# A change to a kernel

A Trainium2 kernel in raw Bass. Each change is traced through the code before it is run; then its result is given, and at the end why.

## The inputs

From the reference program:

~~~python
D_MODEL = 1024
BATCH = 1
SEQ = 256
DEPTH = 1
CONV_CH = 512
CONV_WIDTH = 31
N_HEADS = 8
HEAD_DIM = 64
ATTN_W = N_HEADS * HEAD_DIM
MOBA_BLOCK = 256
MOBA_TOPK = 3
Q_CHUNK = 128
N_EXPERTS = 32
TOP_K = 4
D_FF = D_MODEL
SWIGLU_LIMIT = 7.0
SWIGLU_ALPHA = 1.702
MOE_ROWS = 256
N_IN = 2 * CONV_CH + 3 * ATTN_W + 2 * D_MODEL
EPS = 1e-6
kernel_name = "hybrid_conformer_moba_moe_block"
_drawn_inputs = setup_inputs
def setup_inputs(seed: int = 0) -> dict:
    key = jax.random.key(seed)
    ks = jax.random.split(key, 20)
    L, D, C, A, E, F = DEPTH, D_MODEL, CONV_CH, ATTN_W, N_EXPERTS, D_FF
    n = jax.random.normal
    f32 = jnp.float32
    return {
        "x": n(ks[0], (BATCH, SEQ, D), f32),
        "norm1_g": 1.0 + 0.01 * n(ks[1], (L, D), f32),
        "w_in": n(ks[2], (L, D, N_IN), f32) * D ** -0.5,
        "b_gates": 0.01 * n(ks[3], (L, 2 * D), f32),
        "conv_dw": n(ks[4], (L, CONV_WIDTH, C), f32) * CONV_WIDTH ** -0.5,
        "conv_dw_b": 0.01 * n(ks[5], (L, C), f32),
        "conv_ln_g": 1.0 + 0.01 * n(ks[6], (L, C), f32),
        "conv_ln_b": 0.01 * n(ks[7], (L, C), f32),
        "w_conv_out": n(ks[8], (L, C, D), f32) * C ** -0.5,
        "q_norm_g": 1.0 + 0.01 * n(ks[9], (L, HEAD_DIM), f32),
        "k_norm_g": 1.0 + 0.01 * n(ks[10], (L, HEAD_DIM), f32),
        "w_attn_out": n(ks[11], (L, A, D), f32) * A ** -0.5,
        "w_out": n(ks[12], (L, D, D), f32) * D ** -0.5,
        "norm2_g": 1.0 + 0.01 * n(ks[13], (L, D), f32),
        "w_router": n(ks[14], (L, D, E), f32) * D ** -0.5,
        "b_router": 0.01 * n(ks[15], (L, E), f32),
        "w_up_gate": n(ks[16], (L, E, D, 2 * F), f32) * D ** -0.5,
        "b_up_gate": 0.01 * n(ks[17], (L, E, 2 * F), f32),
        "w_down": n(ks[18], (L, E, F, D), f32) * F ** -0.5,
        "b_down": 0.01 * n(ks[19], (L, E, D), f32),
    }
def setup_inputs(seed=0):
    import zlib
    import numpy as np
    out = dict(_drawn_inputs(seed))
    spreads = {}
    factors = {'norm1_g': 2.987,
     'b_gates': 8.0,
     'conv_dw_b': 8.72,
     'conv_ln_g': 68.217,
     'conv_ln_b': 76.35,
     'q_norm_g': 22.674,
     'k_norm_g': 8.0,
     'b_router': 10.332,
     'b_up_gate': 25.768,
     'b_down': 95.153,
     'norm2_g': 12.052}
    for name, (base, spread) in spreads.items():
        noise = np.random.default_rng([zlib.crc32(name.encode()), seed]).standard_normal(out[name].shape)
        drawn = base * np.exp(spread * noise) if base else spread * noise
        out[name] = __import__('jax').numpy.asarray(drawn.astype(out[name].dtype))
    for name, factor in factors.items():
        out[name] = (out[name] * factor).astype(out[name].dtype)
    return out
~~~

## The kernel

This version passes the check below. Parts that the changes do not touch are left out, as marked.

~~~python
import concourse.bass as bass
from concourse import mybir
from contextlib import ExitStack
F32 = mybir.dt.float32
F32R = mybir.dt.float32r
I32 = mybir.dt.int32
U32 = mybir.dt.uint32
ALU = mybir.AluOpType
ACT = mybir.ActivationFunctionType
AX = mybir.AxisListType
P = 128
T = 256
MT = T // P
D = 1024
KD = D // P
CC = 512
KC = CC // P
TAPS = 31
HEADS = 8
HD = 64
E = 32
TOPK = 4
FF = 1024
# ... lines 24 to 26 left out
SLOTS = 64
MAX_TILES = T // SLOTS
ITEMS = TOPK * T // SLOTS + E + 1
T_FIRST, T_EXPERT, T_TILE = 0, E + 1, E + 1 + ITEMS
TABLE = T_TILE + ITEMS
GROUPS = 9
FAR = 1e30
def hybrid_block(nc, x, norm1_g, w_in, b_gates, conv_dw, conv_dw_b, conv_ln_g, conv_ln_b, w_conv_out,
# ... lines 35 to 37 left out
    with ctx:
        def sb(name, shape, dt=F32):
            return ctx.enter_context(nc.sbuf_tensor(name, shape, dt))
        def sem(name):
            return ctx.enter_context(nc.semaphore(name))
        def sb_placed(name, columns):
# ... lines 44 to 50 stand in the diff
        REG_H = sb("reg_h", [P, 2048])
        REG_U = sb("reg_u", [P, 2048])
        REG_E, E_AT = sb_placed("reg_e", 4096)
        REG_R = sb("reg_r", [P, 1152])
        slots = [REG_E[:, :], DOWN[:, 0:4096], DOWN[:, 4096:8192]]
        def part(name, at, column, n):
            return nc.alloc_sbuf_tensor_at(name, [P, n], F32R, offset=at + 4 * column)
        w_lo = [part("w_lo0", E_AT, 0, 4096), part("w_lo1", DOWN_AT, 0, 4096), part("w_lo2", DOWN_AT, 4096, 4096)]
# ... lines 59 to 67 stand in the diff
            return v.rearrange("p (a b) -> p a b", **kw) if kw else v
        gates = tmp(0, 4096, a=16)
        xn = tmp(0, 2048, a=MT)
        junk = tmp(2048, 1024)
        aT = tmp(4096, 1024, a=KC)
        hp = tmp(5120, KC * (T + TAPS - 1), a=KC)
# ... lines 74 to 88 stand in the diff
        mixT = uT
        u2T = uT
        u2 = REG_E[:, 0:2048].rearrange("p (m d) -> p m d", m=MT)
        bup = REG_E[:, 2048:3072]
# ... lines 93 to 104 stand in the diff
        hotg = REG_R[:, 640:896].rearrange("p (m s) -> p m s", m=MT)
        outs = UP_EVEN[:, 0:2048].rearrange("p (m d) -> p m d", m=MT)
        bdown = sb("bdown", [E, D])
        wr = sb("wr", [P, KD, E])
        ident = sb("ident", [P, P])
        tri = sb("tri", [P, P])
        ones = sb("ones", [P, P])
        iota = sb("iota", [P, T])
        par = sb("par", [P, 46])
        dwT = sb("dwT", [P, KC, TAPS])
        epst = sb("epst", [P, 1])
        st = sb("st", [P, 24])
# ... lines 117 to 122 left out
        brt = sb("brt", [P, E])
        lg = sb("lg", [P, MT, E])
        top = sb("top", [P, MT, 8])
        topi = sb("topi", [P, MT, 8], U32)
        topf = sb("topf", [P, MT, 8])
        gt4 = sb("gt4", [P, MT, TOPK])
        gate = sb("gate", [P, MT, E])
        msk = sb("msk", [P, MT, E])
        pos = sb("pos", [P, MT, E])
        tcol = sb("tcol", [E, 8])
# ... lines 133 to 137 left out
        bias_r = sb("bias_r", [P, 2, 512], F32R)
        sel = sb("sel", [P, P], F32R)
        ys = sb("ys", [P, 2, 512], F32R)
        hotT = sb("hotT", [P, MT, P], F32R)
        g1c, g2c = par[:, 0:8], par[:, 8:16]
        bgc, dwb, lng, lnb = par[:, 16:32], par[:, 32:36], par[:, 36:40], par[:, 40:44]
        qg, kg = par[:, 44:45], par[:, 45:46]
        bank = [ctx.enter_context(nc.psum_tensor(f"bank{i}", [P, 512], F32)) for i in range(8)]
        HG, HL, GA, YB = bank[0:4]
        S_BANKS, T_BANK, O_BANK = bank[4:6], bank[6], bank[7]
        acc = bank[4:8]
        par_in, small_in, bup_in, out_sem = [sem(n) for n in ("par_in", "small_in", "bup_in", "out_sem")]
        x_in = [sem(f"x_in{m}") for m in range(MT)]
        slot_in = [sem(f"slot_in{i}") for i in range(3)]
        g0_in = [sem(f"g0_in{c}") for c in range(4)]
# ... lines 153 to 158 stand in the diff
        bank_full = [sem(f"bank_full{i}") for i in range(4)]
        bank_free = [sem(f"bank_free{i}") for i in range(4)]
        pool_const, qk_scaled, p_scaled = sem("pool_const"), sem("qk_scaled"), sem("p_scaled")
        act_step, dve_step, pool_step = sem("act_step"), sem("dve_step"), sem("pool_step")
        xn_ready, uT_ready = sem("xn_ready"), sem("uT_ready")
        qkT_full, qkT_ready = sem("qkT_full"), sem("qkT_ready")
        ssx, qk_std, rqk_ready = sem("ssx"), sem("qk_std"), sem("rqk_ready")
# ... lines 166 to 168 left out
        cv_done, xc_ready, sqr_ready, std_ready, z_ready, sig_ready, cT_ready = [
            sem(n) for n in ("cv_done", "xc_ready", "sqr_ready", "std_ready", "z_ready", "sig_ready", "cT_ready")]
        gates_pre, gates_ready, mix_ready = [sem(n) for n in ("gates_pre", "gates_ready", "mix_ready")]
        ss2, std2, u2_ready, u2T_ready, v0_ready, expg, tab_ready, gTf, gT_ready, cum_ready = [
            sem(n) for n in ("ss2", "std2", "u2_ready", "u2T_ready", "v0_ready", "expg", "tab_ready", "gTf", "gT_ready", "cum_ready")]
        seeded = sem("seeded")
        bias_hi, bias_ready, cnt_ready, tiles_ready, ends_ready, past_ready = [
            sem(n) for n in ("bias_hi", "bias_ready", "cnt_ready", "tiles_ready", "ends_ready", "past_ready")]
        hot_ready, gathered, xt_ready, hotT_full, scattered, hotT_ready = [
            sem(n) for n in ("hot_ready", "gathered", "xt_ready", "hotT_full", "scattered", "hotT_ready")]
        up_done = [sem(f"up_done{c}") for c in range(KD)]
        down_done = [sem(f"down_done{c}") for c in range(4)]
        h_free, clip_ready, sigm_ready, act_ready, actT_full, actT_ready, y_high, y_ready, moe_step = [
            sem(n) for n in ("h_free", "clip_ready", "sigm_ready", "act_ready", "actT_full",
                             "actT_ready", "y_high", "y_ready", "moe_step")]
# ... lines 184 to 188 left out
        ATT_W, CONV_W, OUT_W = GROUPS, GROUPS + 1, GROUPS + 2
# ... lines 190 to 197 left out
        def w_parts(i):
            k = stream[i][1].shape[1]
            return [t[:, :].rearrange("p (k n) -> p k n", k=k) for t in (w_hi[i % 2], w_lo[i % 3])]
# ... lines 201 to 204 left out
            eng.wait_ge(slot_in[i % 3], 16 * (i // 3 + (1 if i % 3 else 0)))
        U_PAR = 0
        U_XT = 1
# ... lines 208 to 215 stand in the diff
        U_U2T = U_OUT + 4
        U_LOG = U_U2T + 4
        U_TAB = U_LOG + 1
        U_GT = U_TAB + 1
# ... lines 220 to 226 stand in the diff
            eng.wait_ge(bank_full[u % 4], u // 4 + 1)
        def freed(eng, u):
            eng.wait_ge(bank_free[u % 4], u // 4 + 1)
        def used(eng, i):
            full(eng, LAST_USE[i])
        @block.sync
        def _(sp):
# ... lines 234 to 240 left out
            def load_up(par_, c, e):
                sp.dma_start(up[par_][:, c, :], w_up_gate[e, c * P:(c + 1) * P, :]).then_inc(up_in[par_][c], 16)
            def load_down(c, e):
                sp.dma_start(down[:, 2 * c:2 * c + 2, :],
                             w_down[e, 2 * c * P:(2 * c + 2) * P, :].rearrange("(r p) n -> p r n", p=P)
                             ).then_inc(down_in[c], 16)
            for i, (src, dst) in enumerate(stream):
                if i >= 3:
                    used(sp, i - 3)
                if i == 0:
                    for c in range(4):
# ... lines 252 to 260 stand in the diff
            for c in range(4):
                load_up(1, c, 1)
# ... lines 263 to 278 stand in the diff
                    e = sp.snap(2 * pair + a)
                    first1 = sp.value_load(cum[0:1, bass.ds(e + (T_FIRST - 1), 1)], min_val=1, max_val=ITEMS - 1)
                    for c in range(KD):
# ... lines 282 to 311 left out
        def _(pool):
# ... lines 313 to 333 left out
            for q in range(4):
# ... lines 335 to 338 left out
                nc.gpsimd.memset(half_of[q * E:(q + 1) * E, c:c + SLOTS], 1.0).then_inc(pool_const, 1)
            pool.wait_ge(pool_const, 14)
            for i in range(1, len(stream)):
                hi, lo = w_parts(i)
                for b in range(2):
# ... lines 344 to 349 stand in the diff
            def step(ins):
                steps[0] += 1
                ins.then_inc(act_step, 1)
                act.wait_ge(act_step, steps[0])
# ... lines 354 to 409 left out
            for i in range(16):
# ... lines 411 to 419 left out
                if 0 <= h < HEADS:
                    act.wait_ge(nmx_ready, h + 1)
                    s = sc[h % 2]
                    nc.scalar.activation(s[:, 0:P], s[:, 0:P], ACT.Exp, bias=nmx[:, h % 2, 0:1], scale=HD ** -0.5,
# ... lines 424 to 432 stand in the diff
                    if h >= 2:
                        act.wait_ge(pv_done, h - 1)
# ... lines 435 to 452 stand in the diff
            for b in range(2):
                weights_high(OUT_W, b)
            for b in range(4):
                act.wait_ge(mix_ready, b + 1)
                if b == 0:
                    full(act, LAST_USE[GROUPS - 1])
                nc.scalar.activation(u_r[0][:, 2 * b:2 * b + 2, :], mixT[:, 2 * b:2 * b + 2, :], ACT.Identity).then_inc(mix_hi, 1)
# ... lines 460 to 477 stand in the diff
                act.wait_ge(clip_ready, n + 1)
                nc.scalar.activation(ACT_B, ACT_A, ACT.Sigmoid, scale=ALPHA).then_inc(sigm_ready, 1)
                act.wait_ge(actT_full, n + 1)
                nc.scalar.activation(actT, YB[:].rearrange("p (i s) -> p i s", i=4), ACT.Identity).then_inc(actT_ready, 1)
                act.wait_ge(down_done[3], n + 1)
                act.wait_ge(scattered, n + 1)
                nc.scalar.activation(YR, YB[:], ACT.Identity, scale=gslot[:]).then_inc(y_high, 1)
# ... lines 485 to 493 left out
        def _(dve):
            steps = [0]
            def done(ins):
                steps[0] += 1
                ins.then_inc(dve_step, 1)
# ... lines 499 to 504 stand in the diff
            dve.wait_ge(ssx, 1)
            step(nc.vector.reciprocal(st[:, 4:6], st[:, 2:4]))
            for m in range(MT):
                nc.vector.tensor_scalar(xn[:, m, :], hx[:, m, :], st[:, 4 + m:5 + m], None, ALU.mult).then_inc(xn_ready, 1)
# ... lines 509 to 519 left out
            nc.vector.tensor_tensor(u_r[1], uT, u_r[0].bitcast(F32), ALU.subtract).then_inc(u_lo_ready, 1)
            dve.wait_ge(pool_const, 6)
            for b in range(2):
                for u in (U_G + b, U_G + 2 + b):
                    freed(dve, u)
                nc.vector.tensor_tensor(hp[:, 2 * b:2 * b + 2, TAPS - 1:], aT[:, 2 * b:2 * b + 2, :],
# ... lines 526 to 543 stand in the diff
            dve.wait_ge(q_copied, 4)
            for i, t in enumerate((qn, kn)):
                v = t.rearrange("p m (h d) -> p (m h) d", d=HD)
                f = rqk[:, i * 16:i * 16 + 16].unsqueeze(2).to_broadcast([P, 16, HD])
                nc.vector.tensor_tensor(v, v, f, ALU.mult).then_inc(qk_scaled, 1)
# ... lines 549 to 553 left out
            def attention_low(c):
                dve.wait_ge(o_hi, c + 1)
                nc.vector.tensor_tensor(ao_r[1][:, c, :], O_BANK[:, 0:T], ao_r[0][:, c, :].bitcast(F32), ALU.subtract).then_inc(o_read, 1)
            for h in range(HEADS + 1):
                if h < HEADS:
# ... lines 559 to 568 left out
                    nc.vector.tensor_scalar(nmx[:, h % 2, :], mx[:, h % 2, :], -HD ** -0.5, None, ALU.mult).then_inc(nmx_ready, 1)
                if h >= 1:
                    g = h - 1
                    dve.wait_ge(exp_done, 2 * h)
                    nc.vector.reciprocal(rsm[:, g % 2, :], sm[:, g % 2, :]).then_inc(rsm_ready, 1)
                    dve.wait_ge(rsm_ready, h)
# ... lines 575 to 588 stand in the diff
            for c in range(KC):
                ins = nc.vector.tensor_scalar(xc[:, c, :], xc[:, c, :], lng[:, c:c + 1], lnb[:, c:c + 1], ALU.mult, ALU.add)
            ins.then_inc(z_ready, 1)
# ... lines 592 to 598 stand in the diff
            for b in range(4):
                u = U_ATT + b
                full(dve, u)
                freed(dve, LAST_USE[GROUPS - 1])
                nc.vector.tensor_tensor(mixT[:, 2 * b:2 * b + 2, :], bank[u % 4][:].rearrange("p (a b) -> p a b", a=2),
                                        gates[:, 8 + 2 * b:10 + 2 * b, :], ALU.mult).then_inc(bank_free[u % 4], 1)
# ... lines 605 to 608 left out
            for b in range(4):
# ... lines 610 to 613 left out
                nc.vector.tensor_tensor(prod, bank[u % 4][:].rearrange("p (a b) -> p a b", a=2),
                                        gates[:, 2 * b:2 * b + 2, :], ALU.mult).then_inc(bank_free[u % 4], 1)
                freed(dve, u)
                freed(dve, U_ATT + b)
                nc.vector.tensor_tensor(mixT[:, 2 * b:2 * b + 2, :], mixT[:, 2 * b:2 * b + 2, :], prod, ALU.add).then_inc(mix_ready, 1)
# ... lines 619 to 691 stand in the diff
                e = dve.value_load(cum[0:1, bass.ds(n + T_EXPERT, 1)], min_val=0, max_val=E - 1)
# ... lines 693 to 700 stand in the diff
                    nc.vector.tensor_scalar(gcur[:, m:m + 1], gate[:, m, bass.ds(e, 1)], 1.0, None, ALU.mult).then_inc(hot_ready, 1)
                nc.vector.tensor_scalar(sel[:], half_of[:], pick[:, bass.ds(e, 1)], None, ALU.mult).then_inc(hot_ready, 1)
            def gathered_to_xt(n):
                dve.wait_ge(gathered, n + 1)
# ... lines 705 to 710 stand in the diff
                dve.wait_ge(scattered, n + 1)
                nc.vector.tensor_copy(hotT[:], GA[:, 0:T].rearrange("p (m t) -> p m t", m=MT)).then_inc(moe_step, 1)
                nc.vector.tensor_copy(gslot[:], GA[:, T:T + 1]).then_inc(hotT_ready, 1)
                build(n + 1)
                dve.wait_ge(up_done[KD - 1], n + 1)
# ... lines 716 to 726 left out
                for half in range(2):
                    r = slice(half * SLOTS, (half + 1) * SLOTS)
                    ins = nc.vector.tensor_tensor(ys[SLOTS:P, half, :], YR[r, :], ys[0:SLOTS, half, :].bitcast(F32), ALU.subtract)
# ... lines 730 to 734 left out
        def _(pe):
            mm = nc.tensor.matmul
            def claim(u):
                if u >= 4:
                    freed(pe, u - 4)
            def product(o, lhs, rhs, n):
                for k in range(n):
                    ins = mm(o, lhs(k), rhs(k), start=(k == 0), stop=(k == n - 1))
                return ins
# ... lines 744 to 758 left out
            def product3(o, lhs, rhs, n, before=None):
                for k in range(n):
                    if before:
                        before(k)
                    for i, (a, b) in enumerate(((0, 0), (0, 1), (1, 0))):
                        ins = mm(o, lhs(a, k), rhs(b, k), start=(k == 0 and i == 0), stop=(k == n - 1 and i == 2))
                return ins
            def split(i, b):
                pe.wait_ge(w_lo_ready, 2 * (i - 1) + b + 1)
# ... lines 768 to 796 left out
            def token_group(i, base, before=None):
                w = w_parts(i)
                for b in range(2):
                    split(i, b)
                    for m in range(MT):
                        u = base + m
                        if b == 0:
                            claim(u)
                        ins = product3(bank[u % 4][:, b * T:(b + 1) * T], lambda a, k: u_r[a][:, k, m * P:(m + 1) * P],
                                       lambda a, k: w[a][:, k, b * T:(b + 1) * T], KD, before if b == 0 and m == 0 else None)
                        if b == 1:
                            ins.then_inc(bank_full[u % 4], 1)
# ... lines 809 to 846 left out
            def between(i):
                if i == SCORES - 1:
                    qk_transposes()
                if 0 <= i - SCORES < HEADS:
# ... lines 851 to 861 stand in the diff
                if 0 <= i - SCORES - 3 < HEADS:
                    if i == SCORES + 3:
                        freed(pe, U_G + 8)
                        freed(pe, U_G + 9)
                    attend(i - SCORES - 3)
            for i in range(5, GROUPS):
                for b in range(2):
                    slot = 4 * (i - 5) + 2 * b
                    channel_group_bank(i, b, lambda: between(slot))
                    between(slot + 1)
            def branch(i, base, src, b):
# ... lines 873 to 881 left out
                ins.then_inc(bank_full[u % 4], 1)
            pe.wait_ge(o_read, KC)
            for b in range(4):
                branch(ATT_W, U_ATT, ao_r, b)
# ... lines 886 to 917 stand in the diff
            mm(tb[:, E:2 * E], ones[:], msk[:, 0, :], start=True, stop=False)
# ... lines 919 to 960 stand in the diff
                for a in range(2):
                    e = pe.snap(2 * pair + a)
                    first = pe.value_load(cum[0:1, bass.ds(e, 1)], min_val=0, max_val=ITEMS - 1)
                    end = pe.value_load(cum[0:1, bass.ds(e + 1, 1)], min_val=1, max_val=ITEMS - 1)
# ... lines 965 to 1017 left out
~~~

## The check

Each version is built for the chip and then run in the instruction-level simulator with its race detector on. The run must end, and the outputs must be finite and agree with the reference within bounds. A version can fail by a data race, a semaphore race, a deadlock, NaN or inf, wrong values, a read of memory that it has not written, or a refusal by the build. The simulator fills memory that was never written with NaN and refuses most reads of bytes that still belong to an earlier tile. The race detector takes semaphore waits and drains, with what follows from them, as order. Queue order serves between TensorE's matmuls and transposes, except in the row-tile case below; on another engine it does not order a compute instruction's write after an earlier compute instruction's read, whatever the distance. It also counts as data races, when nothing orders them, two engines on one PSUM bank and 32-partition quadrant, reads included; two matmuls from different row tiles of one tiling mode into one bank and quadrant; and two Pool instructions in which different Q7 cores both read or both write the same 16 partitions, the cores being counted from each operand's start partition. A wait on an engine's compute instruction covers its earlier compute instructions. Most reads of SBUF or PSUM bytes last written under another tensor's name are refused, padding included.

## Change 1, to the kernel above

~~~diff
--- before.py
+++ after.py
@@ -44,7 +44,7 @@
             t = sb(name, [P, columns])
             return t, nc.sbuf_base - 4 * columns
         UP_EVEN, EVEN_AT = sb_placed("up_even", KD * 2 * FF)
-        UP_ODD = sb("up_odd", [P, KD * 2 * FF])
+        UP_ODD, ODD_AT = sb_placed("up_odd", KD * 2 * FF)
         DOWN, DOWN_AT = sb_placed("down", KD * D)
         up = [r[:, :].rearrange("p (k n) -> p k n", k=KD) for r in (UP_EVEN, UP_ODD)]
         down = DOWN[:, :].rearrange("p (k n) -> p k n", k=KD)
@@ -59,9 +59,9 @@
         w_hi = [part("w_hi0", EVEN_AT, 0, 4096), part("w_hi1", EVEN_AT, 4096, 4096)]
         u_r = [part(n, EVEN_AT, 8192 + 2048 * i, 2048)[:, :].rearrange("p (k t) -> p k t", k=KD)
                for i, n in enumerate(("u_hi", "u_lo"))]
-        ao_r = [part(n, EVEN_AT, 12288 + 1024 * i, 1024)[:, :].rearrange("p (k t) -> p k t", k=KC)
+        ao_r = [part(n, ODD_AT, 10240 + 1024 * i, 1024)[:, :].rearrange("p (k t) -> p k t", k=KC)
                 for i, n in enumerate(("ao_hi", "ao_lo"))]
-        cv_r = [part(n, EVEN_AT, 14336 + 1024 * i, 1024)[:, :].rearrange("p (k t) -> p k t", k=KC)
+        cv_r = [part(n, ODD_AT, 4096 + 1024 * i, 1024)[:, :].rearrange("p (k t) -> p k t", k=KC)
                 for i, n in enumerate(("cv_hi", "cv_lo"))]
         def tmp(at, n, **kw):
             v = UP_ODD[:, at:at + n]
@@ -74,15 +74,15 @@
         cv = tmp(6272, 1024, a=KC)
         xc = tmp(7296, 1024, a=KC)
         sq = tmp(8320, 1024, a=KC)
-        qn = tmp(9344, 1024, a=MT)
-        kn = tmp(10368, 1024, a=MT)
-        vv = tmp(11392, 1024, a=MT)
-        qT = tmp(12416, 1024, a=KC)
-        kT = tmp(13440, 1024, a=KC)
-        dist = tmp(14464, 384)
-        pT = [tmp(14848 + 384 * i, 384, a=3) for i in range(2)]
-        rstd_c = tmp(15616, 256)
-        std_c = tmp(15872, 256)
+        std_c = tmp(9344, 256)
+        rstd_c = tmp(9600, 256)
+        dist = tmp(9856, 384)
+        qn = tmp(10240, 1024, a=MT)
+        kn = tmp(11264, 1024, a=MT)
+        vv = tmp(12288, 1024, a=MT)
+        qT = tmp(13312, 1024, a=KC)
+        kT = tmp(14336, 1024, a=KC)
+        pT = [tmp(15360 + 384 * i, 384, a=3) for i in range(2)]
         prod = sq[:, 0:2, :]
         hx = REG_H[:, :].rearrange("p (m d) -> p m d", m=MT)
         uT = REG_U[:, :].rearrange("p (k t) -> p k t", k=KD)
@@ -93,12 +93,13 @@
         rows = REG_R[0:46, 512:640]
         dwr = REG_R[0:TAPS, 0:512]
         sc = [REG_R[:, 384 * i:384 * i + 384] for i in range(2)]
-        junk2 = REG_R[:, 0:512]
-        eq = REG_R[:, 896:1024].rearrange("p (j e) -> p j e", j=TOPK)
+        junk2 = REG_R[:, 0:1024]
+        eq = REG_R[:, 512:768].rearrange("p (m j e) -> p m j e", m=MT, j=TOPK)
+        eqg = REG_R[:, 768:1024].rearrange("p (m j e) -> p m j e", m=MT, j=TOPK)
         trow = REG_R[0:1, 640:640 + ITEMS]
         past = REG_R[0:E, 1024:1024 + ITEMS]
         ACT_A, ACT_B, ACT_C, YR = [REG_H[:, 512 * i:512 * i + 512] for i in range(4)]
-        gT = REG_H[0:E, 512:768]
+        gT = REG_R[0:E, 0:T]
         actT = REG_U[:, 0:512].rearrange("p (i s) -> p i s", i=4)
         XT = REG_R[:, 0:512].rearrange("p (k s) -> p k s", k=KD)
         hot = REG_R[:, 512:640].rearrange("p (m s) -> p m s", m=MT)
@@ -153,6 +154,7 @@
         w_hi_ready, w_lo_ready = sem("w_hi_ready"), sem("w_lo_ready")
         u_hi_ready, u_lo_ready = sem("u_hi_ready"), sem("u_lo_ready")
         mix_hi, mix_lo = sem("mix_hi"), sem("mix_lo")
+        rstd2, gT_read, tiles_done = sem("rstd2"), sem("gT_read"), sem("tiles_done")
         cv_hi, cv_lo, o_hi = sem("cv_hi"), sem("cv_lo"), sem("o_hi")
         up_in = [[sem(f"up_in{a}_{c}") for c in range(KD)] for a in range(2)]
         down_in = [sem(f"down_in{c}") for c in range(4)]
@@ -208,8 +210,8 @@
         U_G = U_XT + 4
         def group_use(i, b):
             b += 2 * i
-            return U_G + b + (b > 12) + (b > 14)
-        U_MEAN, U_VAR = U_G + 13, U_G + 16
+            return U_G + b + (b > 16)
+        U_MEAN, U_VAR = U_G + 17, U_G + 19
         U_ATT = U_G + 2 * GROUPS + 2
         U_CONV = U_ATT + 4
         U_OUT = U_CONV + 4
@@ -220,7 +222,7 @@
         U_ENDS = U_GT + 1
         U_ITEMS = U_ENDS + 1
         USES = U_GT + 1
-        SCORES = 4
+        SCORES = 2
         EXPS = SCORES + 1
         LAST_USE = [group_use(i, 1) for i in range(GROUPS)] + [U_ATT + 3, U_CONV + 3, U_OUT + 1, U_OUT + 3]
         def full(eng, u):
@@ -252,9 +254,13 @@
                         sp.dma_start(dst[:, 2 * c:2 * c + 2, :], src[:, 2 * c:2 * c + 2, :]).then_inc(g0_in[c], 16)
                 else:
                     sp.dma_start(dst, src).then_inc(slot_in[i % 3], 16)
-            load_up(0, 6, 0)
+                if i in (4, 5):
+                    load_up(0, i + 2, 0)
+                if i == 11:
+                    load_up(1, 6, 1)
+                    load_up(1, 7, 1)
+            load_up(1, 5, 1)
             used(sp, CONV_W)
-            load_up(0, 7, 0)
             load_down(0, 0)
             load_down(1, 0)
             sp.wait_ge(mix_ready, 4)
@@ -263,16 +269,15 @@
             used(sp, OUT_W)
             load_up(0, 2, 0)
             load_up(0, 3, 0)
-            load_down(2, 0)
-            load_down(3, 0)
             used(sp, OUT_W + 1)
-            for c in (0, 1, 4, 5):
-                load_up(0, c, 0)
             for q in range(4):
                 sp.dma_start(bup[q * E:(q + 1) * E, :].rearrange("e (g f) -> e g f", g=2),
                              b_up_gate.rearrange("e (g h f) -> e g h f", g=2, h=2)[:, :, q % 2, :]).then_inc(bup_in, 16)
-            for c in range(4, KD):
-                load_up(1, c, 1)
+            for c in (0, 1, 4, 5):
+                load_up(0, c, 0)
+            load_down(2, 0)
+            load_down(3, 0)
+            load_up(1, 4, 1)
             sp.wait_ge(cum_ready, 1)
             with sp.Fori(1, E // 2 - 1) as pair:
                 for a in range(2):
@@ -344,6 +349,11 @@
                     pool.wait_ge(w_hi_ready, 2 * (i - 1) + b + 1)
                     nc.gpsimd.tensor_tensor(half_cols(lo, b), half_cols(stream[i][1], b), half_cols(hi, b).bitcast(F32),
                                             ALU.subtract).then_inc(w_lo_ready, 1)
+            pool.wait_ge(bup_in, 64)
+            b2 = bup.rearrange("p (g f) -> p g f", g=2)
+            nc.gpsimd.tensor_copy(bias_r[:], b2).then_inc(bias_hi, 1)
+            pool.wait_ge(bias_hi, 1)
+            nc.gpsimd.tensor_tensor(bias_r[SLOTS:P], b2[SLOTS:P], bias_r[SLOTS:P].bitcast(F32), ALU.subtract).then_inc(bias_ready, 1)
         @block.scalar
         def _(act):
             steps = [0]
@@ -424,9 +434,6 @@
                                          accum_out=sm[:, h % 2, 0:1]).then_inc(exp_done, 1)
                     nc.scalar.activation(s[:, P:3 * P], s[:, P:3 * P], ACT.Exp, bias=nmx[:, h % 2, 1:2], scale=HD ** -0.5,
                                          accum_out=sm[:, h % 2, 1:2]).then_inc(exp_done, 1)
-                if h == HEADS - 1:
-                    full(act, U_VAR)
-                    nc.scalar.activation(std_c, bank[U_VAR % 4][:, 0:T], ACT.Sqrt, bias=epst[:], scale=1.0 / CC).then_inc(bank_free[U_VAR % 4], 1)
                 h = i - EXPS - 1
                 if 0 <= h < HEADS:
                     act.wait_ge(t_full, h + 1)
@@ -435,18 +442,20 @@
                     nc.scalar.activation(pT[h % 2], T_BANK[:, 0:384].rearrange("p (a b) -> p a b", a=3),
                                          ACT.Identity).then_inc(t_read, 1)
                 c, odd = divmod(i - EXPS - 3, 2)
-                if c >= 0 and not odd:
+                if 0 <= c < KC and not odd:
                     act.wait_ge(pv_done, 2 * c + 2)
                     nc.scalar.activation(ao_r[0][:, c, :], O_BANK[:, 0:T], ACT.Identity).then_inc(o_hi, 1)
-            act.wait_ge(z_ready, 1)
-            nc.scalar.activation(sq, xc, ACT.Sigmoid).then_inc(sig_ready, 1)
             for b in range(6):
                 freed(act, group_use(5, b))
             nc.scalar.activation(gates[:, 0:12, :], gates[:, 0:12, :], ACT.Sigmoid).then_inc(gates_ready, 1)
             gate_bank(6, ACT.Sigmoid)
             gate_bank(7, ACT.Sigmoid)
+            full(act, U_VAR)
+            nc.scalar.activation(std_c, bank[U_VAR % 4][:, 0:T], ACT.Sqrt, bias=epst[:], scale=1.0 / CC).then_inc(bank_free[U_VAR % 4], 1)
             for b in range(2):
                 weights_high(CONV_W, b)
+            act.wait_ge(z_ready, 1)
+            nc.scalar.activation(sq, xc, ACT.Sigmoid).then_inc(sig_ready, 1)
             act.wait_ge(cT_ready, 1)
             nc.scalar.activation(cv_r[0], cv, ACT.Identity).then_inc(cv_hi, 1)
             full(act, U_ATT + 3)
@@ -460,18 +469,19 @@
             full(act, U_CONV + 3)
             for b in range(2):
                 weights_high(OUT_W + 1, b)
-            for j in range(4):
-                n, m = divmod(j, 2)
-                freed(act, U_OUT + j)
-                step(nc.scalar.activation(junk2, hx[:, m, n * 512:(n + 1) * 512], ACT.Square,
-                                          accum_out=st[:, 8 + 2 * m + n:9 + 2 * m + n]))
-            for m in range(MT):
-                step(nc.scalar.activation(st[:, 12 + m:13 + m], st[:, 8 + 2 * m:9 + 2 * m], ACT.Identity, bias=st[:, 9 + 2 * m:10 + 2 * m]))
+            for m in range(MT):
+                freed(act, U_OUT + 2 + m)
+                step(nc.scalar.activation(junk2, hx[:, m, :], ACT.Square, accum_out=st[:, 12 + m:13 + m]))
             nc.scalar.activation(st[:, 14:16], st[:, 12:14], ACT.Sqrt, bias=epst[:], scale=1.0 / D).then_inc(std2, 1)
-            for m in range(MT):
-                act.wait_ge(v0_ready, m + 1)
-                nc.scalar.activation(gt4[:, m, :], top[:, m, 0:TOPK], ACT.Exp, bias=st[:, 16 + m:17 + m],
-                                     accum_out=st[:, 18 + m:19 + m]).then_inc(expg, 1)
+            act.wait_ge(rstd2, 1)
+            used(act, OUT_W + 1)
+            for m in range(MT):
+                nc.scalar.activation(u2[:, m, :], hx[:, m, :], ACT.Identity, scale=st[:, 6 + m:7 + m]).then_inc(u2_ready, 1)
+            act.wait_ge(v0_ready, 1)
+            for m in range(MT):
+                ins = nc.scalar.activation(gt4[:, m, :], top[:, m, 0:TOPK], ACT.Exp, bias=st[:, 16 + m:17 + m],
+                                           accum_out=st[:, 18 + m:19 + m])
+            ins.then_inc(expg, 1)
             act.wait_ge(cum_ready, 1)
             items = act.value_load(cum[0:1, E:E + 1], min_val=1, max_val=ITEMS - 1)
             with act.Fori(0, items) as n:
@@ -499,6 +509,8 @@
                 return steps[0]
             def step(ins):
                 dve.wait_ge(dve_step, done(ins))
+            nc.vector.memset(ys[:].bitcast(F32), 0.0).then_inc(y_ready, 1)
+            nc.vector.memset(hotT[:].bitcast(F32), 0.0).then_inc(hotT_ready, 1)
             full(dve, U_PAR)
             step(nc.vector.tensor_copy(par[:], bank[0][:, 0:46]))
             nc.vector.tensor_copy(dwT[:], bank[0][:, 64:64 + KC * TAPS].rearrange("p (c w) -> p c w", c=KC)).then_inc(bank_free[0], 1)
@@ -526,18 +538,21 @@
                                         sq[:, 2 * b:2 * b + 2, :], ALU.mult).then_inc(a_ready, 1)
             dve.wait_ge(a_ready, 2)
             landed = [0] * KC
-            for w in range(TAPS):
-                for c in range(KC):
-                    tap = hp[:, c, w:w + T]
-                    if w == 0:
-                        landed[c] = done(nc.vector.tensor_scalar(cv[:, c, :], tap, dwT[:, c, 0:1], dwb[:, c:c + 1], ALU.mult, ALU.add))
-                    else:
-                        dve.wait_ge(dve_step, landed[c])
-                        ins = nc.vector.scalar_tensor_tensor(cv[:, c, :], tap, dwT[:, c, w:w + 1], cv[:, c, :], ALU.mult, ALU.add)
-                        if w == TAPS - 1 and c == KC - 1:
-                            ins.then_inc(cv_done, 1)
+            def taps(first, end):
+                for w in range(first, end):
+                    for c in range(KC):
+                        tap = hp[:, c, w:w + T]
+                        if w == 0:
+                            landed[c] = done(nc.vector.tensor_scalar(cv[:, c, :], tap, dwT[:, c, 0:1], dwb[:, c:c + 1], ALU.mult, ALU.add))
                         else:
-                            landed[c] = done(ins)
+                            dve.wait_ge(dve_step, landed[c])
+                            ins = nc.vector.scalar_tensor_tensor(cv[:, c, :], tap, dwT[:, c, w:w + 1], cv[:, c, :], ALU.mult, ALU.add)
+                            if w == TAPS - 1 and c == KC - 1:
+                                ins.then_inc(cv_done, 1)
+                            else:
+                                landed[c] = done(ins)
+            early_taps = 20
+            taps(0, early_taps)
             dve.wait_ge(qk_std, 1)
             nc.vector.reciprocal(rqk[:], rqk[:]).then_inc(rqk_ready, 1)
             dve.wait_ge(rqk_ready, 1)
@@ -575,14 +590,17 @@
                     s = sc[g % 2]
                     nc.vector.tensor_scalar(s[:, 0:P], s[:, 0:P], rsm[:, g % 2, 0:1], None, ALU.mult).then_inc(p_scaled, 1)
                     nc.vector.tensor_scalar(s[:, P:3 * P], s[:, P:3 * P], rsm[:, g % 2, 1:2], None, ALU.mult).then_inc(p_scaled, 1)
-                if h == 1:
-                    full(dve, U_MEAN)
-                    nc.vector.scalar_tensor_tensor(xc, bank[U_MEAN % 4][:, 0:T].unsqueeze(1).to_broadcast([P, KC, T]), -1.0 / CC, cv,
-                                                   ALU.mult, ALU.add).then_inc(bank_free[U_MEAN % 4], 1)
-                    freed(dve, U_MEAN)
-                    nc.vector.tensor_tensor(sq, xc, xc, ALU.mult).then_inc(sqr_ready, 1)
+                if h < HEADS:
+                    taps(*[early_taps + (TAPS - early_taps) * (h + i) // HEADS for i in range(2)])
                 if h >= 4 and h % 2 == 0:
                     attention_low((h - 4) // 2)
+            full(dve, U_MEAN)
+            dve.wait_ge(cv_done, 1)
+            nc.vector.scalar_tensor_tensor(xc, bank[U_MEAN % 4][:, 0:T].unsqueeze(1).to_broadcast([P, KC, T]), -1.0 / CC, cv,
+                                           ALU.mult, ALU.add).then_inc(bank_free[U_MEAN % 4], 1)
+            freed(dve, U_MEAN)
+            nc.vector.tensor_tensor(sq, xc, xc, ALU.mult).then_inc(sqr_ready, 1)
+            attention_low(3)
             freed(dve, U_VAR)
             step(nc.vector.reciprocal(rstd_c, std_c))
             step(nc.vector.tensor_tensor(xc, xc, rstd_c.unsqueeze(1).to_broadcast([P, KC, T]), ALU.mult))
@@ -592,7 +610,6 @@
             dve.wait_ge(z_ready, 1)
             dve.wait_ge(sig_ready, 1)
             nc.vector.tensor_tensor(cv, xc, sq, ALU.mult).then_inc(cT_ready, 1)
-            attention_low(3)
             dve.wait_ge(cT_ready, 1)
             dve.wait_ge(cv_hi, 1)
             nc.vector.tensor_tensor(cv_r[1], cv, cv_r[0].bitcast(F32), ALU.subtract).then_inc(cv_lo, 1)
@@ -619,73 +636,70 @@
                 if b >= 1:
                     mix_low(b - 1)
             mix_low(3)
-            for j in range(4):
-                n, m = divmod(j, 2)
-                u = U_OUT + j
+            def add_to_h(n, m):
+                u = U_OUT + 2 * n + m
                 full(dve, u)
                 hs = hx[:, m, n * 512:(n + 1) * 512]
                 nc.vector.tensor_tensor(hs, hs, bank[u % 4][:], ALU.add).then_inc(bank_free[u % 4], 1)
+            for m in range(MT):
+                add_to_h(0, m)
+            for m in range(MT):
+                add_to_h(1, m)
+                for b in range(2):
+                    u = U_U2T + 2 * m + b
+                    full(dve, u)
+                    nc.vector.tensor_tensor(u2T[:, 4 * b:4 * b + 4, m * P:(m + 1) * P],
+                                            bank[u % 4][:].rearrange("p (a b) -> p a b", a=4),
+                                            g2c[:, 4 * b:4 * b + 4].unsqueeze(2).to_broadcast([P, 4, P]),
+                                            ALU.mult).then_inc(bank_free[u % 4], 1)
             dve.wait_ge(std2, 1)
-            step(nc.vector.reciprocal(st[:, 6:8], st[:, 14:16]))
-            used(dve, OUT_W + 1)
-            for m in range(MT):
-                nc.vector.tensor_scalar(u2[:, m, :], hx[:, m, :], st[:, 6 + m:7 + m], None, ALU.mult).then_inc(u2_ready, 1)
-            for j in range(4):
-                m, b = divmod(j, 2)
-                u = U_U2T + j
-                full(dve, u)
-                nc.vector.tensor_tensor(u2T[:, 4 * b:4 * b + 4, m * P:(m + 1) * P],
-                                        bank[u % 4][:].rearrange("p (a b) -> p a b", a=4),
-                                        g2c[:, 4 * b:4 * b + 4].unsqueeze(2).to_broadcast([P, 4, P]),
-                                        ALU.mult).then_inc(bank_free[u % 4], 1)
+            nc.vector.reciprocal(st[:, 6:8], st[:, 14:16]).then_inc(rstd2, 1)
+            dve.wait_ge(rstd2, 1)
             full(dve, U_LOG)
             dve.wait_ge(small_in, 48)
-            nc.vector.tensor_tensor(lg[:], bank[U_LOG % 4][:, 0:MT * E].rearrange("p (m e) -> p m e", m=MT),
-                                    brt[:].unsqueeze(1).to_broadcast([P, MT, E]), ALU.add).then_inc(bank_free[U_LOG % 4], 1)
+            for m in range(MT):
+                ins = nc.vector.scalar_tensor_tensor(lg[:, m, :], bank[U_LOG % 4][:, m * E:(m + 1) * E], st[:, 6 + m:7 + m],
+                                                     brt[:], ALU.mult, ALU.add)
+            ins.then_inc(bank_free[U_LOG % 4], 1)
             freed(dve, U_LOG)
             for m in range(MT):
-                step(nc.vector.max(top[:, m, :], lg[:, m, :]))
-                nc.vector.tensor_scalar(st[:, 16 + m:17 + m], top[:, m, 0:1], -1.0, None, ALU.mult).then_inc(v0_ready, 1)
-                step(nc.vector.max_index(topi[:, m, :], top[:, m, :], lg[:, m, :]))
+                last = done(nc.vector.max(top[:, m, :], lg[:, m, :]))
+            dve.wait_ge(dve_step, last)
+            nc.vector.tensor_scalar(st[:, 16:18], top[:, :, 0], -1.0, None, ALU.mult).then_inc(v0_ready, 1)
+            for m in range(MT):
+                last = done(nc.vector.max_index(topi[:, m, :], top[:, m, :], lg[:, m, :]))
+            dve.wait_ge(dve_step, last)
             step(nc.vector.tensor_copy(topf[:], topi[:]))
-            for m in range(MT):
-                step(nc.vector.tensor_tensor(eq, iota[:, 0:E].unsqueeze(1).to_broadcast([P, TOPK, E]),
-                                             topf[:, m, 0:TOPK].unsqueeze(2).to_broadcast([P, TOPK, E]), ALU.is_equal))
-                nc.vector.tensor_reduce(msk[:, m, :], eq.rearrange("p j e -> p e j"), AX.X, ALU.add).then_inc(tab_ready, 1)
-                dve.wait_ge(expg, m + 1)
-                step(nc.vector.reciprocal(st[:, 18 + m:19 + m], st[:, 18 + m:19 + m]))
-                step(nc.vector.tensor_scalar(gt4[:, m, :], gt4[:, m, :], st[:, 18 + m:19 + m], None, ALU.mult))
-                dve.wait_ge(tab_ready, m + 1)
-                step(nc.vector.tensor_tensor(eq, eq, gt4[:, m, :].unsqueeze(2).to_broadcast([P, TOPK, E]), ALU.mult))
-                nc.vector.tensor_reduce(gate[:, m, :], eq.rearrange("p j e -> p e j"), AX.X, ALU.add).then_inc(gTf, 1)
-                dve.wait_ge(gTf, m + 1)
+            full_shape = [P, MT, TOPK, E]
+            step(nc.vector.tensor_tensor(eq, iota[:, 0:E].unsqueeze(1).unsqueeze(1).to_broadcast(full_shape),
+                                         topf[:, :, 0:TOPK].unsqueeze(3).to_broadcast(full_shape), ALU.is_equal))
+            nc.vector.tensor_reduce(msk[:], eq.rearrange("p m j e -> p m e j"), AX.X, ALU.add).then_inc(tab_ready, 1)
+            dve.wait_ge(expg, 1)
+            step(nc.vector.reciprocal(st[:, 18:20], st[:, 18:20]))
+            step(nc.vector.tensor_tensor(gt4[:], gt4[:], st[:, 18:20].unsqueeze(2).to_broadcast([P, MT, TOPK]), ALU.mult))
+            step(nc.vector.tensor_tensor(eqg, eq, gt4[:].unsqueeze(3).to_broadcast(full_shape), ALU.mult))
+            nc.vector.tensor_reduce(gate[:], eqg.rearrange("p m j e -> p m e j"), AX.X, ALU.add).then_inc(gTf, 1)
             full(dve, U_TAB)
             tb = bank[U_TAB % 4]
-            step(nc.vector.scalar_tensor_tensor(pos[:], tb[:, 0:2 * E].rearrange("p (m e) -> p m e", m=MT), 1.0, msk[:], ALU.add, ALU.mult))
-            done(nc.vector.tensor_scalar(pos[:], pos[:], -1.0, None, ALU.add))
             cn = tb[0:E, 2 * E:2 * E + 1]
             step(nc.vector.tensor_scalar(tcol[:, 0:1], cn, float(SLOTS), 1.0, ALU.is_gt, ALU.add))
             step(nc.vector.scalar_tensor_tensor(tcol[:, 1:2], cn, 2.0 * SLOTS, tcol[:, 0:1], ALU.is_gt, ALU.add))
-            nc.vector.scalar_tensor_tensor(tcol[:, 2:3], cn, 3.0 * SLOTS, tcol[:, 1:2], ALU.is_gt, ALU.add).then_inc(bank_free[U_TAB % 4], 1)
+            nc.vector.scalar_tensor_tensor(tcol[:, 2:3], cn, 3.0 * SLOTS, tcol[:, 1:2], ALU.is_gt, ALU.add).then_inc(tiles_done, 1)
+            dve.wait_ge(tab_ready, 1)
+            nc.vector.scalar_tensor_tensor(pos[:], tb[:, 0:2 * E].rearrange("p (m e) -> p m e", m=MT), 1.0, msk[:],
+                                           ALU.add, ALU.mult).then_inc(bank_free[U_TAB % 4], 1)
             full(dve, U_ENDS)
             nc.vector.tensor_scalar(past, iota[0:E, 0:ITEMS], bank[U_ENDS % 4][0:E, 0:1], None, ALU.is_ge).then_inc(bank_free[U_ENDS % 4], 1)
+            freed(dve, U_TAB)
+            done(nc.vector.tensor_scalar(pos[:], pos[:], -1.0, None, ALU.add))
+            full(dve, U_GT)
+            nc.vector.tensor_copy(gT, bank[U_GT % 4][0:E, 0:T]).then_inc(gT_ready, 1)
             full(dve, U_ITEMS)
             ib = bank[U_ITEMS % 4]
             done(nc.vector.tensor_copy(cum[0:1, T_FIRST:T_FIRST + E + 1], ib[0:1, 0:E + 1]))
             done(nc.vector.tensor_scalar(cum[0:1, T_EXPERT:T_EXPERT + ITEMS], ib[0:1, 64:64 + ITEMS], E - 1.0, None, ALU.min))
             step(nc.vector.tensor_tensor(trow, iota[0:1, 0:ITEMS], ib[0:1, 128:128 + ITEMS], ALU.subtract))
             nc.vector.tensor_scalar(cum[0:1, T_TILE:T_TILE + ITEMS], trow, MAX_TILES - 1.0, None, ALU.min).then_inc(cum_ready, 1)
-            full(dve, U_GT)
-            dve.wait_ge(seeded, 1)
-            nc.vector.tensor_copy(gT, bank[U_GT % 4][0:E, 0:T]).then_inc(gT_ready, 1)
-            dve.wait_ge(bup_in, 64)
-            b2 = bup.rearrange("p (g f) -> p g f", g=2)
-            nc.vector.tensor_copy(bias_r[:], b2).then_inc(bias_hi, 1)
-            dve.wait_ge(bias_hi, 1)
-            nc.vector.tensor_tensor(bias_r[SLOTS:P], b2[SLOTS:P], bias_r[SLOTS:P].bitcast(F32), ALU.subtract).then_inc(bias_ready, 1)
-            nc.vector.memset(ys[:].bitcast(F32), 0.0).then_inc(y_ready, 1)
-            nc.vector.memset(hotT[:].bitcast(F32), 0.0).then_inc(hotT_ready, 1)
-            nc.vector.memset(ACT_C, 0.0).then_inc(h_free, 1)
             dve.wait_ge(cum_ready, 1)
             dve.wait_ge(pool_const, 14)
             def build(n):
@@ -693,8 +707,9 @@
                 j = dve.value_load(cum[0:1, bass.ds(n + T_TILE, 1)], min_val=0, max_val=MAX_TILES - 1)
                 slot = iota[:, bass.ds(j * SLOTS, SLOTS)]
                 for m in range(MT):
+                    nc.vector.tensor_scalar(hot[:, m, :], slot, pos[:, m, bass.ds(e, 1)], None, ALU.is_equal).then_inc(hot_ready, 1)
+                for m in range(MT):
                     place = pos[:, m, bass.ds(e, 1)]
-                    nc.vector.tensor_scalar(hot[:, m, :], slot, place, None, ALU.is_equal).then_inc(hot_ready, 1)
                     nc.vector.tensor_scalar(hotg[:, m, :].rearrange("p (r s) -> p r s", r=2),
                                             slot.unsqueeze(1).to_broadcast([P, 2, SLOTS]),
                                             place, None, ALU.is_equal).then_inc(hot_ready, 1)
@@ -705,6 +720,9 @@
                 nc.vector.tensor_tensor(XT, GA[:].rearrange("p (k s) -> p k s", k=KD),
                                         g2c.unsqueeze(2).to_broadcast([P, KD, SLOTS]), ALU.mult).then_inc(xt_ready, 1)
             build(0)
+            dve.wait_ge(seeded, 1)
+            dve.wait_ge(gT_read, 1)
+            nc.vector.memset(ACT_C[:, 0:1], 0.0).then_inc(h_free, 1)
             gathered_to_xt(0)
             items = dve.value_load(cum[0:1, E:E + 1], min_val=1, max_val=ITEMS - 1)
             with dve.Fori(0, items) as n:
@@ -851,11 +869,11 @@
                     scores(i - SCORES)
                 if 0 <= i - SCORES - 2 < HEADS:
                     transposed_probs(i - SCORES - 2)
-                if i == SCORES + 1:
+                if i == 12:
                     pe.wait_ge(cv_done, 1)
                     claim(U_MEAN)
                     product(bank[U_MEAN % 4][:, 0:T], lambda k: ones[:], lambda k: cv[:, k, :], KC).then_inc(bank_full[U_MEAN % 4], 1)
-                if i == SCORES + 5:
+                if i == 14:
                     pe.wait_ge(sqr_ready, 1)
                     claim(U_VAR)
                     product(bank[U_VAR % 4][:, 0:T], lambda k: ones[:], lambda k: sq[:, k, :], KC).then_inc(bank_full[U_VAR % 4], 1)
@@ -886,32 +904,44 @@
             pe.wait_ge(cv_lo, 1)
             for b in range(4):
                 branch(CONV_W, U_CONV, cv_r, b)
-            for n in range(2):
-                token_group(OUT_W + n, U_OUT + 2 * n,
-                            (lambda k: pe.wait_ge(mix_lo, k // 2 + 1)) if n == 0 else None)
-            for j in range(4):
-                freed(pe, U_OUT + j)
-            for m in range(MT):
-                for n in range(2):
-                    ins = mm(acc[2 * m + n][:], ident[:], hx[:, m, n * 512:(n + 1) * 512], start=True, stop=False, skip_group_check=True)
-            ins.then_inc(seeded, 1)
-            for m in range(MT):
-                pe.wait_ge(u2_ready, m + 1)
+            token_group(OUT_W, U_OUT, lambda k: pe.wait_ge(mix_lo, k // 2 + 1))
+            def transpose_h(m):
+                freed(pe, U_OUT + m)
+                freed(pe, U_OUT + 2 + m)
                 for b in range(2):
                     u = U_U2T + 2 * m + b
                     claim(u)
                     for j in range(4):
                         k = 4 * b + j
-                        ins = nc.tensor.transpose(bank[u % 4][:, j * P:(j + 1) * P], u2[:, m, k * P:(k + 1) * P], ident[:])
+                        ins = nc.tensor.transpose(bank[u % 4][:, j * P:(j + 1) * P], hx[:, m, k * P:(k + 1) * P], ident[:])
                     ins.then_inc(bank_full[u % 4], 1)
-            for b in range(4):
-                freed(pe, U_U2T + b)
+            def logits(m):
+                for b in range(2):
+                    freed(pe, U_U2T + 2 * m + b)
+                return product(bank[U_LOG % 4][:, m * E:(m + 1) * E], lambda k: u2T[:, k, m * P:(m + 1) * P], lambda k: wr[:, k, :], KD)
+            w = w_parts(OUT_W + 1)
+            for b in range(2):
+                split(OUT_W + 1, b)
+            for m in range(MT):
+                u = U_OUT + 2 + m
+                claim(u)
+                for b in range(2):
+                    ins = product3(bank[u % 4][:, b * T:(b + 1) * T], lambda a, k: u_r[a][:, k, m * P:(m + 1) * P],
+                                   lambda a, k: w[a][:, k, b * T:(b + 1) * T], KD)
+                    if b == 1:
+                        ins.then_inc(bank_full[u % 4], 1)
+                    elif m == 1:
+                        transpose_h(0)
             pe.wait_ge(small_in, 48)
             claim(U_LOG)
-            for m in range(MT):
-                ins = product(bank[U_LOG % 4][:, m * E:(m + 1) * E], lambda k: u2T[:, k, m * P:(m + 1) * P], lambda k: wr[:, k, :], KD)
-            ins.then_inc(bank_full[U_LOG % 4], 1)
-            pe.wait_ge(tab_ready, MT)
+            logits(0)
+            transpose_h(1)
+            logits(1).then_inc(bank_full[U_LOG % 4], 1)
+            for m in range(MT):
+                for n in range(2):
+                    ins = mm(acc[2 * m + n][:], ident[:], hx[:, m, n * 512:(n + 1) * 512], start=True, stop=False, skip_group_check=True)
+            ins.then_inc(seeded, 1)
+            pe.wait_ge(tab_ready, 1)
             claim(U_TAB)
             tb = bank[U_TAB % 4]
             mm(tb[:, 0:E], tri[:], msk[:, 0, :], start=True, stop=True)
@@ -919,42 +949,46 @@
             mm(tb[:, E:2 * E], tri[:], msk[:, 1, :], start=False, stop=True)
             mm(tb[0:E, 2 * E:2 * E + 1], msk[:, 0, :], ones[:, 0:1], start=True, stop=False)
             mm(tb[0:E, 2 * E:2 * E + 1], msk[:, 1, :], ones[:, 0:1], start=False, stop=True).then_inc(bank_full[U_TAB % 4], 1)
-            pe.wait_ge(gTf, MT)
-            claim(U_GT)
-            for m in range(MT):
-                ins = mm(bank[U_GT % 4][0:E, m * P:(m + 1) * P], gate[:, m, :], ident[:], start=True, stop=True)
-            ins.then_inc(bank_full[U_GT % 4], 1)
-            freed(pe, U_TAB)
+            pe.wait_ge(tiles_done, 1)
             claim(U_ENDS)
             mm(bank[U_ENDS % 4][0:E, 0:1], tri[0:E, 0:E], tcol[:, 2:3], start=True, stop=False)
             mm(bank[U_ENDS % 4][0:E, 0:1], ident[0:E, 0:E], tcol[:, 2:3], start=False, stop=True).then_inc(bank_full[U_ENDS % 4], 1)
+            pe.wait_ge(gTf, 1)
+            claim(U_GT)
+            for m in range(MT):
+                ins = mm(bank[U_GT % 4][0:E, m * P:(m + 1) * P], gate[:, m, :], ident[:], start=True, stop=True)
+            ins.then_inc(bank_full[U_GT % 4], 1)
             freed(pe, U_ENDS)
             claim(U_ITEMS)
             ib = bank[U_ITEMS % 4]
             mm(ib[0:1, 0:E + 1], tcol[:, 2:3], tri[0:E, 0:E + 1], start=True, stop=True)
             mm(ib[0:1, 64:64 + ITEMS], ones[0:E, 0:1], past, start=True, stop=True)
             mm(ib[0:1, 128:128 + ITEMS], tcol[:, 2:3], past, start=True, stop=True).then_inc(bank_full[U_ITEMS % 4], 1)
-            pe.wait_ge(gT_ready, 1)
-            for m in range(MT):
-                for n in range(2):
-                    mm(acc[2 * m + n][:], gT[:, m * P:(m + 1) * P], bdown[:, n * 512:(n + 1) * 512],
-                       start=False, stop=False, skip_group_check=True)
             def scatter():
                 for m in range(MT):
                     for half in range(2):
                         ins = mm(acc[2 * m + half][:], hotT[:, m, :], ys[:, half, :], start=False, stop=False, skip_group_check=True)
                 ins.then_inc(scattered, 1)
             def gather(n):
-                pe.wait_ge(hot_ready, 7 * n + 7)
+                pe.wait_ge(hot_ready, 7 * n + MT)
                 for k in range(KD):
                     for m in range(MT):
                         ins = mm(GA[:, k * SLOTS:(k + 1) * SLOTS], u2[:, m, k * P:(k + 1) * P], hot[:, m, :],
                                  start=(m == 0), stop=(m == MT - 1))
                 ins.then_inc(gathered, 1)
+            def down_biases(m):
+                for n in range(2):
+                    ins = mm(acc[2 * m + n][:], gT[:, m * P:(m + 1) * P], bdown[:, n * 512:(n + 1) * 512],
+                             start=False, stop=False, skip_group_check=True)
+                return ins
+            pe.wait_ge(gT_ready, 1)
+            down_biases(0)
+            down_biases(1).then_inc(gT_read, 1)
+            pe.wait_ge(u2_ready, MT)
+            freed(pe, U_TAB)
+            gather(0)
             pe.wait_ge(bias_ready, 1)
             pe.wait_ge(cum_ready, 1)
-            freed(pe, U_LOG)
-            gather(0)
             places = [(b_[half * SLOTS:(half + 1) * SLOTS, :], (2 * g + half) * 512)
                       for g, b_ in enumerate((HG, HL)) for half in range(2)]
             with pe.Fori(0, E // 2) as pair:
~~~

### Trace

1. Hunks in order.
- UP_ODD becomes placed. ao_r moves to odd 10240..12288 and cv_r to odd 4096..6144.
- std_c, rstd_c, dist, qn, kn, vv, qT, kT and pT get new columns.
- junk2 widens to 1024; eq/eqg take REG_R 512..1024; gT moves to REG_R[0:32, 0:256].
- New semaphores: rstd2, gT_read, tiles_done.
- U_MEAN = U_G+17, U_VAR = U_G+19, SCORES = 2, EXPS = 3.
- SP load order changes. Pool takes over bias_r.
- ACT: std_c and sigmoid move; squares are taken per m; ACT writes u2.
- DVE: early memsets; taps split 20 + 11; mean moved; router vectorised; `build` reordered; h_free comes after build(0).
- PE: mean at 12, variance at 14; hx is transposed; ENDS comes before GT; gather waits 7n+2.

2. Use numbers. `b + (b > 16)` maps 0..16 to themselves and 17 to 18, so MEAN 17 and VAR 19 fill the holes and U_ATT = U_G+20. With U_PAR=0, U_XT=1, U_G=5: U_ATT=25, U_CONV=29, U_OUT=33, U_U2T=37, U_LOG=41, U_TAB=42, U_GT=43, U_ENDS=44, U_ITEMS=45. MEAN is u=22 on bank 2, after u=18 (gate 3). VAR is u=24 on bank 0, after u=20 (gate 5). ACT and DVE both increment bank_free, but each reuse is claimed, so values stay ordered.

3. Odd-half aliasing. Could ao_r overwrite live qn/kn? ACT writes `ao_r[0]` after `pv_done` 2, DVE writes `ao_r[1]` after ACT's `o_hi`, and PE issued the qk transposes earlier, in between(1). Every byte of both pairs is written under its own name before PE reads it. Closed.

4. SP loads into odd. At i=11, `used(8)` waits for U_G+18, full after between(14) on PE. The last attend is i-5=7 at between(12), so vv, qT, kT and pT (12288..16128) are dead when chunks 6 and 7 land. i=12 waits LAST_USE[9] = U_ATT+3, so ao_r is dead before `load_up(1, 5, 1)`. Chunk 2 over cv_r follows `used(sp, CONV_W)`. Chunk 4 (8192..10240: xc tail, sq, std_c, rstd_c, dist) comes after OUT_W+1.

5. SP loads into even and DOWN. Even chunks 6 and 7 (12288..16384) held only the old ao_r and cv_r, so i=4,5 is safe. Chunks 2,3 are w_hi1 after OUT_W; 0,1,4,5 are w_hi0 and u_r after OUT_W+1. Each up_in and down_in still receives one first load.

6. Deadlock around attention. PE between(12) waits cv_done. taps at h=0 is (20,21), at h=4 (25,26), at h=7 (29,31). DVE h=7 needs scores(7), issued at between(9). attend(6) at between(11) may need attention_low(2): DVE does it at h=8, after exp_done 16 and o_hi 3; ACT gives o_hi 3 at i=10 from attend(5) at between(10). attention_low(3) needs attend(7), after the mean product in between(12), which needs cv_done and the claim on bank 2 after u=18 (gate 3). ACT c=3 falls at i=12, and `0 <= c < KC` drops c=4 at i=14. The printed lines form no cycle. The ACT lines 411 to 419 are left out.

7. After attention. DVE computes xc and sq, then PE's variance at between(14) precedes U_G+18 full. ACT gate_bank(7) waits for that, then takes std_c. DVE sends z_ready only after U_VAR is freed, and ACT waits z_ready after that free. Closed.

8. Output projection. PE m=0 fills u=35; m=1, b=0 goes into u=36, then transpose_h(0) waits freed 33 and 35. DVE order is add 33, 34, 35, then u2T from 37, 38, then add 36. Claims 37, 38 need 33, 34; PE then finishes u=36. transpose_h(1) claims 39, 40 against 35, 36. U_LOG=41 claims bank 1 from 37. Each wait has an earlier producer. u2T overlays mixT: PE waited mix_lo 4 before the transposes whose full DVE waits for.

9. Router value. u2T now holds hx·g2, and the logits are multiplied by st[:, 6+m], a per-token partition scalar, before brt is added: the same algebra. DVE waits rstd2 before reading it. ACT's squares wait freed(35+m), covering the n=0 add since DVE increments in order. `accum_out` at 12+m, with a step after it, feeds the square root.

10. Does u2 race? ACT waits `used(act, OUT_W+1)`, so REG_E's weights are dead, and PE gather waits u2_ready 2. The memset into ACT_C hits hx[:,1,0]: DVE waited expg 1, behind ACT's u2 reads, and seeded, behind PE's reads.

11. Router vectors. eq is [P,2,4,32], three free dimensions, fitting the three 3-D patterns the Trainium skill gives in "DVE: scalar operands, raw-bit mode, write accounting and state across instructions". eqg is separate, so the msk reduction keeps its input. gt4, st 18:20 and topi are each waited for. One `expg` increment covers both exponentials.

12. Table chain. tcol yields tiles_done and PE writes ENDS in bank 0 while DVE reads TAB in bank 2. GT is bank 3, ITEMS bank 1 after U_LOG. DVE takes ENDS, GT, ITEMS in PE's order. pos's second write waits freed(U_TAB), and the later step covers it. hotg over eqg: GT required gTf, and DVE waited full(U_GT). gT's bytes were last junk2, ordered by std2; XT overwrites gT only after gT_read.

13. Weakened hot wait. gather(n) waits 7n+2; build issues two hot writes first, then hotg 2, gcur 2, sel 1, still 7. Could PE use sel too early? For n=0, h_free now comes after build(0). xt_ready is also after build in each trip. Later trips issue build(n+1) before the wait on up_done, after which the HG/HL reads follow. The PE consumer lines 965 to 1017 are left out; the printed orders cover these paths. gather(0) into GA (bank 2) waits freed(U_TAB). gather(n+1) follows the hotT and gslot reads, since those precede build.

14. Pool bias. The second instruction starts at partition 64, so core 0 touches what core 4 wrote. The Trainium skill's GPSIMD reference asks for a completion wait there, and `pool.wait_ge(bias_hi, 1)` is it. bup_in 64 matches four loads; PE waits bias_ready. Operands are SBUF only.

15. Early memsets of ys and hotT touch dedicated tensors, and each gives one increment as before. ACT_C shrinks to one column; its loop writer is left out, though nothing printed reads it whole before a write.

16. No fault was found. The riskiest access is PE's use of sel and hotg after the shorter hot wait, closed by h_free and xt_ready being issued after build. The forecast is a pass, with residual doubt in the omitted loop bodies.

Verdict before the run: it passes the check (chance of passing: 80 in 100).

### Result

The version passed the check.

## Why change 1 passed

A near version deadlocked:

~~~text
DeadlockException: Deadlock detected!
simulate(): machine quiescent with 29 timeline(s) still parked — deadlock:
  core 0 I-1009: parked on SemWait { wait: SyncWait { sync_type: semaphore, id: 170, ant_name: Some("s_full"), wait_mode: sem_ge_imm, wait_value: Some(3), wait_reg: None }, receive_overhead_ns: 11 }
  core 0 I-2053: parked on SemWait { wait: SyncWait { sync_type: semaphore, id: 180, ant_name: Some("cv_done"), wait_mode: sem_ge_imm, wait_value: Some(1), wait_reg: None }, receive_overhead_ns: 12 }
[cut]
~~~

From that version to this one:

~~~diff
--- before.py
+++ after.py
@@ -870,9 +870,9 @@
                 if 0 <= i - SCORES - 2 < HEADS:
                     transposed_probs(i - SCORES - 2)
-                if i == SCORES + 1:
+                if i == 12:
                     pe.wait_ge(cv_done, 1)
                     claim(U_MEAN)
                     product(bank[U_MEAN % 4][:, 0:T], lambda k: ones[:], lambda k: cv[:, k, :], KC).then_inc(bank_full[U_MEAN % 4], 1)
-                if i == SCORES + 5:
+                if i == 14:
                     pe.wait_ge(sqr_ready, 1)
                     claim(U_VAR)
~~~

The easiest place to break was the order between PE's mean product and DVE's split convolution. DVE now runs `taps(0, early_taps)`, 20 taps, and spreads the other 11 over the eight heads, so `cv_done` comes only from the last tap at h = 7. That head needs `scores(7)`, which PE issues in `between(9)` because SCORES is 2. The line `if i == 12:` puts `pe.wait_ge(cv_done, 1)` after all the scores. `attend(7)` follows the mean in `between(12)`, and DVE needs nothing from it before the last tap.

The near version had `if i == SCORES + 1:`, which is i = 3. There PE has issued `scores(0)` and `scores(1)`, then waits for `cv_done` to reach 1. DVE has run the taps of h = 0 and h = 1 and needs the third scores, which `between(4)` would issue. The message prints both waits: `s_full` at 3 and `cv_done` at 1. That the first is DVE's at h = 2 is likely, since the line that waits on `s_full` is left out.

The deciding rule comes from the code and the message: a wait must not stand in an engine's program before the work that its producer needs from that engine. The variance at `if i == 14:` follows in the same way, since `sqr_ready` comes after the head loop.

The trace in hindsight. Step 6 decided it: it runs the tap ranges to (29,31) at h = 7, places `scores(7)` in `between(9)` and finds the `cv_done` wait in `between(12)` free of a cycle. Recounted, those numbers hold. Step 16 ranks the shorter `hot_ready` wait as the riskiest access; the near run shows that the `cv_done` wait was the easier one to break. Step 6 left ACT's omitted lines open, and step 13 left the PE lines that consume `sel` and `hotg`; step 15 left the writer of `ACT_C`. The pass settles these for the simulator. A run on a chip: not run.

To carry over. When a producer's work is spread over a loop that another engine feeds, list what its last portion needs from that engine, and check that the engine's wait for the finished result stands after all of it in program order.
